# A change to a kernel

A Trainium2 kernel in Tile. Each change is traced through the code before it is run; then its result is given, and at the end why.

## The inputs

From the reference program:

~~~python
D_MODEL = 1024
BATCH = 1
SEQ = 256
DEPTH = 1
CHUNK = 64
N_META = 16
BLOCK = math.gcd(N_META, CHUNK)
N_MIXERS = 2
N_LAYERS_A = (DEPTH + N_MIXERS - 1) // N_MIXERS
N_LAYERS_B = DEPTH // N_MIXERS
EPS = 1e-6
D_FF = 2816
A_HEADS = 8
A_DK = D_MODEL // 2 // A_HEADS
A_DV = D_MODEL // A_HEADS
A_CONV = 4
A_QK = A_HEADS * A_DK
A_V = A_HEADS * A_DV
A_COLS = 2 * A_QK + 2 * A_V + 2 * A_HEADS
B_HEADS = 8
B_DK = 128
B_DV = D_MODEL // B_HEADS
B_F = B_HEADS * B_DK
B_I = B_HEADS * B_DV
B_COLS = 2 * B_F + 2 * B_I
DEPTH_2 = 2
N_A_LAYERS = DEPTH_2 // 2
N_B_LAYERS = DEPTH_2 - N_A_LAYERS
NEG_INF = -1e30
GDN_QK_HEADS = 8
GDN_V_HEADS = 16
GDN_HEAD_DIM = 128
GDN_QK_DIM = GDN_QK_HEADS * GDN_HEAD_DIM
GDN_V_DIM = GDN_V_HEADS * GDN_HEAD_DIM
GDN_CONV_DIM = 2 * GDN_QK_DIM + GDN_V_DIM
GDN_IN_DIM = GDN_CONV_DIM + GDN_V_DIM + 2 * GDN_V_HEADS
GDN_CONV_WIDTH = 4
GDN_CHUNK = 64
SWA_Q_HEADS = 16
SWA_KV_HEADS = 4
SWA_GROUP = SWA_Q_HEADS // SWA_KV_HEADS
SWA_WINDOW = 128
def setup_inputs(seed=0):
    out = dict(first_inputs(seed))
    for name, value in second_inputs(seed + 1).items():
        if name != "x":
            out[name + "_2"] = value
    return out
def setup_inputs(seed=0):
    import zlib
    import numpy as np
    out = dict(_drawn_inputs(seed))
    spreads = {}
    factors = {'a_conv_b': 3.451,
     'a_norm_w_2': 4.205,
     'a_out_norm_w_2': 6.774,
     'kv_norm_w_2': 8.0,
     'b_norm_w_2': 8.0,
     'b_sinks_2': 197.091,
     'ffn_norm_w_2': 4.184,
     'ffn_conv_b_2': 4.063,
     'final_norm_w_2': 22.533,
     'rel_bias_table_2': 3.201}
    for name, (base, spread) in spreads.items():
        noise = np.random.default_rng([zlib.crc32(name.encode()), seed]).standard_normal(out[name].shape)
        drawn = base * np.exp(spread * noise) if base else spread * noise
        out[name] = jnp.asarray(drawn.astype(out[name].dtype))
    for name, factor in factors.items():
        out[name] = (out[name] * factor).astype(out[name].dtype)
    return out
~~~

## The kernel

This version passes the check below. Parts that the changes do not touch are left out, as marked.

~~~python
import math
from contextlib import ExitStack, contextmanager
import numpy as np
import concourse.bass as bass
import concourse.tile as tile
from concourse import mybir
from concourse._compat import with_exitstack
F32 = mybir.dt.float32
F32R = mybir.dt.float32r
I32 = mybir.dt.int32
AF = mybir.ActivationFunctionType
ALU = mybir.AluOpType
# ... lines 13 to 15 left out
D = 1024
KD = 8
NM = 16
SEQ = 256
TT = NM + SEQ
KF = 22
EPS = 1e-6
# ... lines 23 to 30 left out
NCOL = WO_C + 1
# ... lines 32 to 37 left out
class Weave:
# ... lines 39 to 45 left out
    def step(self):
        while self.fillers:
            try:
                r = next(self.fillers[0])
# ... lines 50 to 52 left out
            if r is None:
# ... lines 54 to 57 left out
    def advance(self, c, pool):
        try:
            cost, lat = next(c[1])
# ... lines 61 to 71 left out
    def run(self, conc):
        while self.chains or self.active or self.delayed or self.fillers:
# ... lines 74 to 78 left out
            for pool in (self.delayed, self.active):
                for c in pool:
                    if pick is None and c[0] <= self.now:
                        pick = (c, pool)
            if pick is not None:
# ... lines 84 to 88 left out
def stack_kernel(ctx, tc, w, xt, cols, rows, gw, baw, rel, kc, kb, out, dbg=None, stop=None):
    nc = tc.nc
    V, S, P_, T_ = nc.vector, nc.scalar, nc.gpsimd, nc.tensor
    const = ctx.enter_context(tc.tile_pool(name="const", bufs=1))
    wraw = ctx.enter_context(tc.tile_pool(name="wraw", bufs=4))
    wspl = ctx.enter_context(tc.tile_pool(name="wspl", bufs=5))
    act_p = ctx.enter_context(tc.tile_pool(name="act", bufs=1))
    wk = ctx.enter_context(tc.tile_pool(name="wk", bufs=2))
    sm = ctx.enter_context(tc.tile_pool(name="sm", bufs=2))
    pp = ctx.enter_context(tc.tile_pool(name="pp", bufs=1, space=PSUM))
    rot = [0]
    def ps_mm(tag=None):
        if tag is None:
            rot[0] += 1
            tag = "st" if rot[0] % 3 == 0 else "mm"
        return pp.tile([128, 512], F32, name=tag, tag=tag, bufs=2 if tag == "st" else 4)
    def ps_ax():
# ... lines 106 to 122 stand in the diff
        with tc.tile_pool(name="wx", bufs=3) as pool:
            state["extra"], state["end"] = pool, (first + tiles) // 8
            yield
            state["extra"] = None
    def ahead(hf):
        while state["next"] < NH and state["next"] <= hf:
            load_half(state["next"])
            state["next"] += 1
    def wtile(base, i):
        t = base + i
        hf = t // 8
        ahead(hf + 2)
        hi, lo = state["half"][hf]
        c = (t % 8) * 128
        return hi[:, c:c + 128], lo[:, c:c + 128]
    h = act_p.tile([128, KD, TT], F32, name="h")
    xh = act_p.tile([128, KD, TT], F32R, name="xh")
    xl = act_p.tile([128, KD, TT], F32R, name="xl")
    colt = const.tile([128, NCOL], F32, name="colt")
# ... lines 142 to 150 stand in the diff
    gd_mask = kct[:, K_GD:K_GD + 128]
# ... lines 152 to 158 stand in the diff
        tc.add_manual_dep(then.ins, first.ins.name,
                          mybir.DependencyInfo(mybir.DependencyClass.NoSync, mybir.DependencyReason.DATA),
                          reason="order")
    lastsilu = [None]
    background = []
    def gcol(i, k):
        return colt[:, G_COL + i * 8 + k:G_COL + i * 8 + k + 1]
    def mm3(ps, wt, x, first, last):
        hi, lo = wt
        xhh, xll = x
        T_.matmul(ps, hi, xhh, start=first, stop=False)
        T_.matmul(ps, hi, xll, start=False, stop=False)
        T_.matmul(ps, lo, xhh, start=False, stop=last)
    def proj_m(base, m, kt, rhs, T, tag=None):
        ps = ps_mm(tag)[:, :T]
# ... lines 174 to 180 stand in the diff
            for k in range(kt):
                xhh, xll = rhs(k)
                wts = [wtile(base, j * kt + k) for j in range(group)]
                for j in range(group):
                    T_.matmul(pss[j], wts[j][0], xhh, start=(k == 0), stop=False)
                for j in range(group):
# ... lines 187 to 192 stand in the diff
        for m in range(m, nm):
            evac(m, proj_m(base, m, kt, rhs, T))
    def rsqrt_dve(v, n, pool):
        y = pool.tile([128, n], F32, name="rq_y")
        t = pool.tile([128, n], F32, name="rq_t")
        V.tensor_scalar(out=t.bitcast(I32), in0=v.bitcast(I32), scalar1=1, scalar2=None,
                        op0=ALU.logical_shift_right)
        V.tensor_scalar(out=y.bitcast(I32), in0=t.bitcast(I32), scalar1=-1, scalar2=0x5f3759df,
                        op0=ALU.mult, op1=ALU.add)
        for _ in range(3):
            V.tensor_tensor(out=t, in0=v, in1=y, op=ALU.mult)
            V.tensor_tensor(out=t, in0=t, in1=y, op=ALU.mult)
            V.tensor_scalar(out=t, in0=t, scalar1=-0.5, scalar2=1.5, op0=ALU.mult, op1=ALU.add)
            V.tensor_tensor(out=y, in0=t, in1=y, op=ALU.mult)
        return y
    class Norm:
        def __init__(self, T):
            self.T = T
            self.acc = wk.tile([128, TT], F32, name="acc", tag="acc", bufs=2)
            self.n = 0
        def add(self, src, warm=True):
            a = self.acc[:, :self.T]
            if self.n == 0:
                S.activation(out=a, in_=src, func=AF.Square)
            else:
                sq = wk.tile([128, TT], F32, name="sq", tag="sq", bufs=3)
                S.activation(out=sq[:, :self.T], in_=src, func=AF.Square)
                if self.n < KD - 1:
                    V.tensor_tensor(out=a, in0=a, in1=sq[:, :self.T], op=ALU.add)
                else:
                    self.last = sq
            self.n += 1
# ... lines 225 to 261 stand in the diff
        V.scalar_tensor_tensor(out=xl[:, k, t0:], in0=hk, scalar=gcol(gi, k),
                               in1=xh[:, k, t0:].bitcast(F32), op0=ALU.mult, op1=ALU.subtract)
    def prep_full(k, gi, t0, rb):
        hk = h[:, k, t0:]
        T = TT - t0
        xn = wk.tile([128, TT], F32, name="xn", tag="sq", bufs=3)
        V.scalar_tensor_tensor(out=xn[:, :T], in0=hk, scalar=gcol(gi, k), in1=rb[:, :T],
# ... lines 269 to 274 stand in the diff
        S.copy(dh, src)
        V.tensor_tensor(out=dl, in0=src, in1=dh.bitcast(F32), op=ALU.subtract)
    def done(name):
        if dbg is not None and name in dbg:
            nc.sync.dma_start(out=dbg[name], in_=h)
        return stop == name
    def down(base, kt, rhs, T, t0, post, fin, group=0):
        if post is None:
            def evac(m, ps):
                V.tensor_tensor(out=h[:, m, t0:], in0=ps, in1=h[:, m, t0:], op=ALU.add)
                fin(m)
            proj(base, KD, kt, rhs, T, evac, group)
            return
        gi, half = post
        nrm = Norm(T)
        with tc.tile_pool(name="yg", bufs=1) as yp:
            yg = yp.tile([128, KD, TT], F32, name="yg")
            def evac(m, ps):
# ... lines 293 to 305 stand in the diff
            pend = {}
            def evac(m, ps):
                j = m // 2
                if background and m % 2 == 0:
                    background.pop(0)()
                t = wk.tile([128, TT], F32, name="fu", tag=f"fu{m % 2}", bufs=3 - m % 2)[:, :T]
                if conv is None:
                    V.tensor_tensor(out=t, in0=ps, in1=rb[:, :T], op=ALU.mult)
# ... lines 314 to 319 stand in the diff
                        V.scalar_tensor_tensor(out=t[:, d:], in0=ps[:, :T - d], scalar=wc(2 - d), in1=t[:, d:],
                                               op0=ALU.mult, op1=ALU.add)
                if m % 2 == 0:
                    S.activation(out=t, in_=t, func=AF.Silu)
                    pend[j] = t
                else:
# ... lines 326 to 344 stand in the diff
        if m == KD - 1:
            for k in range(KD):
# ... lines 347 to 353 stand in the diff
        a = pool.tile([128, n], F32, name="lg_a")
        V.scalar_tensor_tensor(out=a, in0=x, scalar=-1.0, in1=x, op0=ALU.mult, op1=ALU.max)
        e = pool.tile([128, n], F32, name="lg_e")
        ins = S.activation(out=e, in_=a, func=AF.Exp, scale=-1.0)
        if dep is not None:
            after(dep, ins)
        V.tensor_scalar(out=a, in0=e, scalar1=2.0, scalar2=None, op0=ALU.add)
        V.reciprocal(a, a)
        y = pool.tile([128, n], F32, name="lg_y")
        V.tensor_tensor(out=y, in0=e, in1=a, op=ALU.mult)
        V.tensor_tensor(out=a, in0=y, in1=y, op=ALU.mult)
        V.tensor_scalar(out=e, in0=a, scalar1=1.0 / 17.0, scalar2=None, op0=ALU.mult)
        for d in (15, 13, 11, 9, 7, 5, 3):
            V.scalar_tensor_tensor(out=e, in0=e, scalar=1.0 / d, in1=a, op0=ALU.add, op1=ALU.mult)
        V.scalar_tensor_tensor(out=e, in0=e, scalar=1.0, in1=y, op0=ALU.add, op1=ALU.mult)
        return e
    n2 = Norm(SEQ)
    def fin(m):
        prep(m, 4, NM)
        if m == KD - 1:
            for k in range(KD):
                n2.add(h[:, k, NM:])
    with tc.tile_pool(name="ml", bufs=1) as mp, tc.tile_pool(name="mw", bufs=2) as mq, more_weights(base, 32 * KD):
        qk = mp.tile([128, 8, TT], F32, name="qk")
        va = mp.tile([128, 3, 8, 130], F32, name="va")
        hh = mp.tile([128, 8, SEQ], F32R, name="mhh")
        hl = mp.tile([128, 8, SEQ], F32R, name="mhl")
# ... lines 381 to 386 left out
        def ev_qk(m, ps):
            c = (4, 5, 6, 7, 0, 1, 2, 3)[m]
            zr = wk.tile([128, TT], F32, name="zr", tag="fu0", bufs=3)
            V.tensor_tensor(out=zr, in0=ps, in1=rb, op=ALU.mult)
            wc = lambda tap: colt[:, AC_W + tap * 8 + c:AC_W + tap * 8 + c + 1]
            y = wk.tile([128, TT], F32, name="cy", tag="fu1", bufs=2)
            S.activation(out=y, in_=zr, func=AF.Identity, scale=wc(3), bias=colt[:, AC_B + c:AC_B + c + 1])
            for d in (1, 2, 3):
                V.scalar_tensor_tensor(out=y[:, d:], in0=zr[:, :TT - d], scalar=wc(3 - d), in1=y[:, d:],
                                       op0=ALU.mult, op1=ALU.add)
            lastsilu[0] = S.activation(out=qk[:, c, :], in_=y, func=AF.Silu)
        def ev_v(m, ps):
            vr = wk.tile([128, TT], F32, name="vr", tag="fu0", bufs=3)
            V.tensor_tensor(out=vr, in0=ps, in1=rb, op=ALU.mult)
            pt = ps_ax()
            T_.transpose(pt[:, 0:128], vr[:, NM:NM + 128], ident)
            T_.transpose(pt[:, 128:256], vr[:, NM + 128:], ident)
            T_.transpose(pt[:16, 256:384], vr[:, 0:NM], ident)
            S.copy(va[:, 1:3, m, 0:128], pt[:, 0:256].rearrange("p (a b) -> p a b", a=2))
            S.copy(va[:16, 0, m, 0:128], pt[:16, 256:384])
        proj(base, 4, KD, xrhs(0), TT, ev_v, group=4)
        def vp(m):
            ev_v(m, proj_m(base, vpos[m], KD, xrhs(0), TT))
        def kqp(m):
            ev_qk(m, proj_m(base, kqpos[m], KD, xrhs(0), TT))
# ... lines 412 to 415 left out
        psg = ps_ax()
        for k in range(KD):
            mm3(psg[:16, :TT], (gwh[:, k, :], gwl[:, k, :]), (xh[:, k, :], xl[:, k, :]), k == 0, k == KD - 1)
        gr = mp.tile([16, TT], F32, name="gr")
        V.tensor_tensor(out=gr, in0=psg[:16, :TT], in1=rb[:16, :], op=ALU.mult)
        kqp(0)
        vp(4)
        pgt = ps_ax()
        for i, (o, n) in enumerate(((0, 128), (NM, 128), (NM + 128, 128))):
            T_.transpose(pgt[:, i * 16:i * 16 + 16], gr[:, o:o + n], ident[:16, :16])
        V.tensor_tensor(out=g_sb, in0=pgt[:, 0:48].rearrange("p (a b) -> p a b", a=3),
                        in1=rowt[:, 0:16].unsqueeze(1).to_broadcast([128, 3, 16]), op=ALU.add)
# ... lines 428 to 432 left out
        V.tensor_scalar(out=fx, in0=fx, scalar1=0.0, scalar2=None, op0=ALU.min)
        V.scalar_tensor_tensor(out=lff, in0=lg, scalar=-2.0, in1=fx, op0=ALU.mult, op1=ALU.add)
        kqp(1)
        vp(5)
        psf = ps_ax()
        T_.matmul(psf[:16, 0:8], tri[:16, :16], lf[:16, 0, :], start=True, stop=True)
        T_.matmul(psf[:, 8:16], tri, lf[:, 1, :], start=True, stop=False)
        T_.matmul(psf[:, 8:16], ones[:16, :], lf[:16, 0, :], start=False, stop=True)
        T_.matmul(psf[:, 16:24], tri, lf[:, 2, :], start=True, stop=False)
        T_.matmul(psf[:, 16:24], ones, lf[:, 1, :], start=False, stop=False)
        T_.matmul(psf[:, 16:24], ones[:16, :], lf[:16, 0, :], start=False, stop=True)
# ... lines 444 to 446 left out
        V.scalar_tensor_tensor(out=G_[:16, 0, :], in0=psf[:16, 0:8], scalar=-1.0, in1=g_sb[:16, 0, 0:8],
                               op0=ALU.mult, op1=ALU.add)
        V.scalar_tensor_tensor(out=G_[:, 1:3, :], in0=psf[:, 8:24].rearrange("p (a b) -> p a b", a=2), scalar=-1.0,
                               in1=g_sb[:, 1:3, 0:8], op0=ALU.mult, op1=ALU.add)
        kqp(2)
        vp(6)
        pst = ps_ax()
# ... lines 454 to 456 left out
        gt = mp.tile([8, TT], F32, name="gt")
        V.tensor_copy(gt, pst[:8, :TT])
        mt = mp.tile([8, TT], F32, name="mt")
        V.tensor_tensor_scan(out=mt, data0=gt, data1=gt, initial=0.0, op0=ALU.max, op1=ALU.max)
        kqp(3)
        vp(7)
        psm = ps_ax()
        for i in range(2):
            T_.transpose(psm[:, i * 8:i * 8 + 8], mt[:, NM + i * 128:NM + i * 128 + 128], ident[:8, :8])
# ... lines 466 to 470 left out
        def sc(hd):
# ... lines 472 to 474 left out
            pa = ps_ax()
            for i in range(2):
                T_.matmul(pa[:, i * 128:i * 128 + 128], M_[:, i, hd:hd + 1].to_broadcast([128, 128]), ident,
                          start=True, stop=True)
            T_.matmul(pa[:16, 256:512], kh[:, 0:NM], qh[:, NM:], start=True, stop=True)
            wx = mq.tile([128, 384], F32, name="wx", tag="wx", bufs=3)
            V.scalar_tensor_tensor(out=wx[:, 0:256], in0=pa[:, 0:256], scalar=G_[:, 1, hd:hd + 1],
                                   in1=ml_mask, op0=ALU.subtract, op1=ALU.max)
            V.scalar_tensor_tensor(out=wx[:, 256:384], in0=pa[:, 128:256], scalar=G_[:, 2, hd:hd + 1],
                                   in1=ml_mask[:, 0:128], op0=ALU.subtract, op1=ALU.max)
            exp_after(S.activation(out=wx, in_=wx, func=AF.Exp, scale=-1.0))
            wm = mq.tile([16, 256], F32, name="wm", tag="wm", bufs=3)
            exp_after(S.activation(out=wm, in_=pa[:16, 0:256], func=AF.Exp, scale=-1.0, bias=G_[:16, 0, hd:hd + 1]))
            pq = ps_mm()
            T_.matmul(pq[:, 0:256], kh[:, NM:NM + 128], qh[:, NM:], start=True, stop=True)
            T_.matmul(pq[:, 256:384], kh[:, NM + 128:], qh[:, NM + 128:], start=True, stop=True)
            V.scalar_tensor_tensor(out=wm, in0=pa[:16, 256:512], scalar=0.125, in1=wm, op0=ALU.mult, op1=ALU.mult)
            V.scalar_tensor_tensor(out=wx, in0=pq[:, 0:384], scalar=0.125, in1=wx, op0=ALU.mult, op1=ALU.mult)
            wms[hd], wxs[hd] = wm, wx
        def num(hd):
# ... lines 495 to 502 left out
            dn = sm.tile([128, 2], F32, name="dn", tag="dn")
# ... lines 504 to 506 left out
            V.reciprocal(dn, dn)
            hb = mq.tile([128, 2, 128], F32, name="hb", tag="hb")
            for i in range(2):
                S.activation(out=hb[:, i, :], in_=pnv[:, i, 0:128], func=AF.Copy, scale=dn[:, i:i + 1])
            pns[hd] = hb
        def fin_head(hd):
            hb = pns.pop(hd)
            pt = ps_ax()
# ... lines 515 to 518 left out
            split(hh[:, hd, :], hl[:, hd, :], y)
        def ogp(m):
            ps = proj_m(base, ogpos[m], KD, xrhs(NM), SEQ)
            t = wk.tile([128, TT], F32, name="ot", tag="fu0", bufs=3)
            V.tensor_tensor(out=t[:, :SEQ], in0=ps, in1=rb[:, NM:], op=ALU.mult)
            og = mq.tile([128, SEQ], F32, name="og", tag="og", bufs=6)
            S.activation(out=og, in_=t[:, :SEQ], func=AF.Tanh, scale=0.5)
# ... lines 526 to 530 left out
        V.tensor_tensor(out=em, in0=F_, in1=M_, op=ALU.add)
        exp_after(S.activation(out=em, in_=em, func=AF.Exp, scale=-1.0))
        V.tensor_scalar(out=em, in0=em, scalar1=2.0, scalar2=None, op0=ALU.mult)
        sc(0)
        sc(1)
        for i in range(8):
            num(i)
            if i % 2 == 0 and i < 8:
                ogp(4 + i // 2)
            if i + 2 < 8:
                sc(i + 2)
            if i:
                fin_head(i - 1)
        fin_head(7)
        base += 24 * KD
        down(base, 8, lambda k: (hh[:, k, :], hl[:, k, :]), SEQ, NM, (3, False), fin, group=4)
# ... lines 547 to 553 stand in the diff
    def zero(i, j):
        nc.gpsimd.dma_start(out=xyd[i][:, 2 * j:2 * j + 2, :].rearrange("p a (b c) -> p (a b) c", c=128),
# ... lines 556 to 568 stand in the diff
            return gp.tile([128, SEQ], F32, name="u1k", tag="u1k", bufs=58)
        def unit_r():
            return gp.tile([128, SEQ], F32R, name="u1k", tag="u1k", bufs=58)
        Vn = gp.tile([128, 2, 16, 128], F32, name="Vn")
        bat = unit()
        nc.gpsimd.dma_start(out=bat, in_=baw.rearrange("p a b -> p (a b)"))
        bah, bal = unit_r(), unit_r()
        split(bah, bal, bat)
        bah = bah.rearrange("p (a b) -> p a b", a=KD)
        bal = bal.rearrange("p (a b) -> p a b", a=KD)
        r16 = [gp.tile([128, 4, 128], F32, name=f"R16_{i}") for i in range(2)]
        for r in r16:
# ... lines 581 to 587 stand in the diff
            for d in (1, 2, 3):
                V.scalar_tensor_tensor(out=y[:, d:], in0=ps[:, :SEQ - d], scalar=wc(3 - d), in1=y[:, d:],
                                       op0=ALU.mult, op1=ALU.add)
# ... lines 591 to 597 stand in the diff
            sq = wk.tile([128, TT], F32, name="sq", tag="sq", bufs=3)
            S.activation(out=sq[:, :SEQ], in_=dst, func=AF.Square)
            fill.later(sumsq(m, sq), 4.5)
        def sumsq(m, sq):
            for i in range(2):
                T_.matmul(pss[:, i * 16 + m:i * 16 + m + 1], sq[:, i * 128:i * 128 + 128], ones[:, 0:1],
                          start=True, stop=True)
            fill.mark("q", m)
            yield 0.43, 0.0
        def qkp(m):
            ps = ps_mm()[:, :SEQ]
            for k in range(KD):
                mm3(ps, wtile(base, m * KD + k), xrhs(NM)(k), k == 0, k == KD - 1)
                yield
            ev_qk(m, ps)
        def vp(m):
            ps = ps_mm(None if m < 8 else "st")[:, :SEQ]
            b0 = base + (128 + m * KD if m < 8 else 192 + (2 + m) * KD)
            for k in range(KD):
                mm3(ps, wtile(b0, k), xrhs(NM)(k), k == 0, k == KD - 1)
                yield
            y = conv4(16 + m, ps)
            if m < 8:
                lastsilu[0] = S.activation(out=y, in_=y, func=AF.Silu)
            else:
                t = wk.tile([128, TT], F32, name="vs", tag="fu1", bufs=2)[:, :SEQ]
                S.activation(out=t, in_=y, func=AF.Tanh, scale=0.5)
# ... lines 625 to 628 left out
        def vt(m, y):
            pt = ps_ax()
            for i in range(2):
                T_.transpose(pt[:, i * 128:i * 128 + 128], y[:, i * 128:i * 128 + 128], ident)
            for i in range(2):
                S.activation(out=Vn[:, i, m, :], in_=pt[:, i * 128:i * 128 + 128], func=AF.Copy,
                             scale=(nk if m < 8 else nkh)[:, i, m // 2:m // 2 + 1])
# ... lines 636 to 639 left out
        def gates():
            psb = ps_ax()
            for k in range(KD):
                mm3(psb[:32, :SEQ], (bah[:, k, :], bal[:, k, :]), xrhs(NM)(k), k == 0, k == KD - 1)
            S.copy(bar, psb[:32, :SEQ])
            yield 2.6, 2.0
            pbt = ps_ax()
# ... lines 647 to 666 left out
        def norms():
            psv = pss[:, 0:32].rearrange("p (a b) -> p a b", a=2)
            V.tensor_scalar(out=ssk, in0=psv[:, :, 0:8], scalar1=EPS, scalar2=None, op0=ALU.add)
            V.tensor_scalar(out=nq2, in0=psv[:, :, 8:16], scalar1=EPS, scalar2=4.0 * 128.0 * EPS,
                            op0=ALU.add, op1=ALU.mult)
            sskf = ssk.rearrange("p a b -> p (a b)")
            rk = rsqrt_dve(sskf, 16, gp)
            V.tensor_tensor(out=nk.rearrange("p a b -> p (a b)"), in0=sskf, in1=rk, op=ALU.mult)
            V.tensor_scalar(out=nkh, in0=nk, scalar1=0.5, scalar2=None, op0=ALU.mult)
            V.reciprocal(rk2.rearrange("p a b -> p (a b)"), sskf)
            fill.mark("n")
            yield 0.0, 0.0
        def gates2():
# ... lines 680 to 688 left out
            ex(out=bt, in_=bab[:, :, 0:16], func=AF.Exp, scale=-1.0)
            btf = bt.rearrange("p a b -> p (a b)")
            V.tensor_scalar(out=btf, in0=btf, scalar1=1.0, scalar2=None, op0=ALU.add)
            V.reciprocal(btf, btf)
# ... lines 693 to 698 left out
            pgc = ps_ax()
            for i in range(2):
                T_.matmul(pgc[:, i * 16:i * 16 + 16], tri, gg[:, i, :], start=True, stop=True)
            T_.matmul(pgc[:, 32:48], ones, gg[:, 0, :], start=True, stop=True)
            V.tensor_copy(gc, pgc[:, 0:32].rearrange("p (a b) -> p a b", a=2))
            V.tensor_tensor(out=gx, in0=pgc[:, 32:48], in1=gc[:, 0, :], op=ALU.subtract)
# ... lines 705 to 710 left out
        def zp(m):
            ps = ps_mm("st")[:, :SEQ]
            b0 = base + 192 + (m if m < 10 else m + 8) * KD
            for k in range(KD):
                mm3(ps, wtile(b0, k), xrhs(NM)(k), k == 0, k == KD - 1)
                yield
            t = wk.tile([128, TT], F32, name="zt", tag="fu1", bufs=2)[:, :SEQ]
            S.activation(out=t, in_=ps, func=AF.Tanh, scale=0.5)
# ... lines 719 to 722 left out
        def stage1(q8):
            kt, qt = kT.pop(q8), qT.pop(q8)
            pk = ps_mm("mm")
            T_.matmul(pk[:, 0:256], kt[:, 0:128], kt, start=True, stop=True)
            T_.matmul(pk[:, 256:384], kt[:, 128:256], kt[:, 128:256], start=True, stop=True)
            pq = ps_mm("mm")
            T_.matmul(pq[:, 0:256], kt[:, 0:128], qt, start=True, stop=True)
            T_.matmul(pq[:, 256:384], kt[:, 128:256], qt[:, 128:256], start=True, stop=True)
            U, A[q8], N21[q8] = [unit(), unit()], [unit(), unit(), unit()], unit()
            for j in range(2):
                vh = 2 * q8 + j
                pg = ps_ax()
# ... lines 735 to 738 left out
                for i in range(2):
                    V.scalar_tensor_tensor(out=dc[:, i * 256:i * 256 + 128], in0=pg[:, i * 128:i * 128 + 128],
                                           scalar=gc[:, i, vh:vh + 1], in1=gd_mask, op0=ALU.subtract, op1=ALU.min)
                ex(out=dc[:, 128:256], in_=pg[:, 128:256], func=AF.Exp, bias=gx[:, vh:vh + 1])
# ... lines 743 to 748 left out
                c0 = 4 * (q8 % 4) + 2 * j
                nc.sync.dma_start(out=ud[q8 // 4][:, c0:c0 + 2, :], in_=U[j])
# ... lines 751 to 760 left out
        def invert(hf):
            B = gp.tile([128, 16, 16], F32, name="B", tag="B", bufs=1)
            for a, src in enumerate(diag(ud[hf], 16)):
# ... lines 764 to 775 left out
            S.copy(Y, X.rearrange("p i j -> p j i"))
            for a, dst in enumerate(diag(xyd[hf], 32)):
# ... lines 778 to 780 left out
        def levels(q8):
            u = [unit(), unit()]
            for j in range(2):
                c0 = 4 * (q8 % 4) + 2 * j
                nc.sync.dma_start(out=u[j], in_=ud[q8 // 4][:, c0:c0 + 2, :])
# ... lines 786 to 793 left out
            def us(g, r0, nr, c0, ncl):
                return u[g // 2][r0:r0 + nr, (g % 2) * 128 + c0:(g % 2) * 128 + c0 + ncl]
# ... lines 796 to 820 left out
            for b in (32, 96):
                S.copy(r32[b:b + 32], pr[b:b + 32, 0:128].rearrange("p (g n) -> p g n", g=4))
# ... lines 823 to 840 left out
            S.copy(r64[64:128], pr[64:128, 0:256].rearrange("p (g n) -> p g n", g=4))
# ... lines 842 to 848 left out
        def solve(q8, Y):
# ... lines 850 to 854 left out
            for j in range(2):
                vh = 2 * q8 + j
                T_.matmul(pw[:, j * 128:j * 128 + 128], Y[:, 2 * j], Vn[:, 0, vh, :], start=True, stop=True)
                S.activation(out=pc[:, 2 * j, :], in_=pw[:, j * 128:j * 128 + 128], func=AF.Copy,
                             scale=cc[:, 0, vh:vh + 1])
# ... lines 860 to 864 left out
            V.tensor_tensor(out=Vn[:, 1, 2 * q8:2 * q8 + 2, :], in0=Vn[:, 1, 2 * q8:2 * q8 + 2, :],
                            in1=pw2[:, 0:256].rearrange("p (a b) -> p a b", a=2), op=ALU.subtract)
            yield 0.43, 1.0
            pw3 = ps_mm("mm")
            for j in range(2):
                vh = 2 * q8 + j
                T_.matmul(pw3[:, j * 128:j * 128 + 128], Y[:, 2 * j + 1], Vn[:, 1, vh, :], start=True, stop=True)
                S.activation(out=pc[:, 2 * j + 1, :], in_=pw3[:, j * 128:j * 128 + 128], func=AF.Copy,
                             scale=cc[:, 1, vh:vh + 1])
            yield 0.43, 1.0
            yield from outp(q8, pc)
        def outp(q8, pc):
            aa = A.pop(q8)
            po = ps_mm("mm")
            ss = sm.tile([128, 4], F32, name="ss", tag="ss")
# ... lines 880 to 890 left out
            rv = sm.tile([128, 4], F32, name="rv", tag="rv")
# ... lines 892 to 895 left out
            ro = rsqrt_dve(rv, 4, sm)
            for g in range(4):
                S.activation(out=ob[g], in_=po[:, g * 128:g * 128 + 128], func=AF.Copy, scale=ro[:, g:g + 1])
# ... lines 899 to 902 left out
            for j in range(2):
# ... lines 904 to 906 left out
                V.scalar_tensor_tensor(out=y, in0=pt[:, j * 256:j * 256 + 256], scalar=colt[:, WO_C:WO_C + 1],
# ... lines 908 to 911 left out
            fill.mark("h", q8)
        base_o = base + 48 * KD
        def op_first():
            pss = [ps_mm("st")[:, :SEQ], ps_mm("st")[:, :SEQ], ps_ax()[:, :SEQ], ps_ax()[:, :SEQ]]
            for k in range(16):
                while ("h", k // 2) not in fill.done:
                    yield ("h", k // 2)
                for j in range(4):
                    mm3(pss[j], wtile(base_o, j * 16 + k), (hhs[k], hls[k]), k == 0, k == 15)
                    yield
            for j in range(4):
# ... lines 923 to 930 stand in the diff
                       ([("g",)], front(0)), ([("s", 0)], invert(0)), ([("s", 0)], front(1)),
                       ([("s", 1), ("i", 0)], invert(1))]
        fill.chains += [([("i", q8 // 4)] + ([("h", q8 - 2)] if q8 > 1 else []), levels(q8)) for q8 in range(8)]
        fill.run(4)
        for m in range(4, KD):
            ev_o(m, proj_m(base_o, m, 16, lambda k: (hhs[k], hls[k]), SEQ))
# ... lines 937 to 955 stand in the diff
        nc.gpsimd.dma_start(out=relt, in_=rel)
        kbt = ap_.tile([33, 384], F32, name="kbt")
        nc.gpsimd.dma_start(out=kbt, in_=kb)
        msk = ap_.tile([16, 384], F32, name="msk")
        nc.gpsimd.dma_start(out=msk, in_=bass.AP(tensor=kb.tensor, offset=kb.offset + 32 * 384,
                                                 ap=[[0, 16], [1, 384]]))
        pb = ps_ax()
        T_.matmul(pb[:16, 0:384], relt, kbt[:32, :], start=True, stop=True)
        bv = ap_.tile([16, 384], F32, name="bv")
        V.tensor_tensor(out=bv, in0=pb[:16, 0:384], in1=msk, op=ALU.add)
        dv_ = dr.tile([128, 16, 384], F32, name="dv_")
# ... lines 967 to 973 left out
        hh = ap_.tile([128, 8, SEQ], F32R, name="ahh")
        hl = ap_.tile([128, 8, SEQ], F32R, name="ahl")
        def ev_kv(m, ps):
            if m < 2:
                V.tensor_tensor(out=kk[:, m, :], in0=ps, in1=rb[:, :SEQ], op=ALU.mult)
            else:
                t = wk.tile([128, TT], F32, name="vtt", tag="fu0", bufs=3)[:, :SEQ]
                S.copy(t, ps)
                pt = ps_ax()
                for i in range(2):
                    T_.transpose(pt[:, i * 128:i * 128 + 128], t[:, i * 128:i * 128 + 128], ident)
                for i in range(2):
                    S.activation(out=vt[:, i, (m - 2) * 128:(m - 2) * 128 + 128], in_=pt[:, i * 128:i * 128 + 128],
                                 func=AF.Copy, scale=rt[:, i:i + 1])
        proj(base, 4, KD, xrhs(NM), SEQ, ev_kv, group=4)
        base += 4 * KD
        for k in range(KD):
            prep(k, 8, NM)
        qts, pts = {}, {}
        def qp(m):
            ps = proj_m(base, m, KD, xrhs(NM), SEQ)
            qt = aq.tile([128, SEQ], F32, name="qt", tag="qt", bufs=2)
            V.tensor_tensor(out=qt, in0=ps, in1=rb[:, :SEQ], op=ALU.mult)
# ... lines 997 to 999 left out
        def sco(m):
            qt = qts.pop(m)
            h0 = hq_of(m, 0)
            mx = sm.tile([128, 2, 2], F32, name="mx", tag="mx")
# ... lines 1004 to 1020 left out
            nm = sm.tile([128, 2, 2], F32, name="nm", tag="nm")
            dn = sm.tile([128, 2, 2], F32, name="adn", tag="adn", bufs=3)
            es = sm.tile([128, 2, 2], F32, name="es", tag="es")
            for hf in range(2):
# ... lines 1025 to 1027 left out
                V.tensor_scalar(out=nm[:, hf, :], in0=mx[:, hf, :], scalar1=sk, scalar2=-1.0,
                                op0=ALU.max, op1=ALU.mult)
                S.activation(out=s[:, 0:128], in_=s[:, 0:128], func=AF.Exp, bias=nm[:, hf, 0:1],
                             accum_out=dn[:, hf, 0:1])
                S.activation(out=s[:, 128:384], in_=s[:, 128:384], func=AF.Exp, bias=nm[:, hf, 1:2],
                             accum_out=dn[:, hf, 1:2])
                S.activation(out=es[:, hf, :], in_=nm[:, hf, :], func=AF.Exp, bias=sk)
            V.tensor_tensor(out=dn, in0=dn, in1=es, op=ALU.add)
            V.reciprocal(dn, dn)
            pts[m] = (ss, dn)
        def pv(m):
            ss, dn = pts.pop(m)
            pTs = []
            for hf in range(2):
                pt = ps_ax()
# ... lines 1043 to 1045 left out
                S.copy(pT, pt[:, 0:384])
# ... lines 1047 to 1062 left out
            px = ps_ax()
            for i in range(2):
                T_.transpose(px[:, i * 128:i * 128 + 128], on[:, i * 128:i * 128 + 128], ident)
            S.copy(hh[:, m, :], px[:, 0:256])
            V.tensor_tensor(out=hl[:, m, :], in0=px[:, 0:256], in1=hh[:, m, :].bitcast(F32), op=ALU.subtract)
        qp(0)
        sco(0)
        qp(1)
        sco(1)
        for m in range(8):
            if m + 2 < 8:
                qp(m + 2)
# ... lines 1075 to 1093 stand in the diff
                               op0=ALU.mult, op1=ALU.mult)
        nc.sync.dma_start(out=out[:, k, :], in_=o)
def _tiles(wm, order):
    k, m = wm.shape
    t = wm.reshape(k // 128, 128, m // 128, 128).transpose(2, 0, 1, 3)
    return t[order].reshape(-1, 128, 128)
def _buckets():
    n = np.arange(128)
    nf = np.maximum(n, 1).astype(np.float32)
    large = 16 + (np.log(nf / np.float32(16)) / np.float32(math.log(8.0)) * np.float32(16)).astype(np.int32)
    return np.where(n < 16, n, np.minimum(large, 31))
def layout(inputs):
    f = lambda n: np.asarray(inputs[n])
    x, meta = f("x"), f("meta_tokens")
    xt = np.concatenate([meta, x[0]], 0).T.reshape(8, 128, TT).transpose(1, 0, 2)
    ff = [m for j in range(KF) for m in (j, KF + j)]
# ... lines 1110 to 1113 left out
    gi = f("a_w_in_2")[0]
# ... lines 1115 to 1117 left out
    parts += [_tiles(gi[:, :6144], [*range(8, 16), *range(8), *range(16, 24), *range(32, 42), *range(24, 32), *range(42, 48)]),
              _tiles(f("a_w_out_2")[0], d8)]
    parts += [_tiles(up[0], ff), _tiles(dn[0], d8)]
    hp = [hh for j in range(4) for hh in (j, 4 + j)] + [hh for j in range(4) for hh in (8 + j, 12 + j)]
    wq = f("b_w_q_2")[0].reshape(D, 16, 64)[:, hp].reshape(D, D)
    wo2 = f("b_w_o_2")[0].reshape(16, 64, D)[hp].reshape(D, D)
# ... lines 1124 to 1133 left out
    col = lambda a: a.reshape(-1, 128).T
# ... lines 1135 to 1140 left out
    cols = np.concatenate(cl, 1)
    rows = np.concatenate([f("a_gate_b")[0], f("a_dt_bias_2")[0], f("a_a_log_2")[0], f("b_sinks_2")[0]])[None]
    gw = ai[:, 3072:].reshape(8, 128, 16).transpose(1, 0, 2)
    baw = gi[:, 6144:].reshape(8, 128, 32).transpose(1, 0, 2)
# ... lines 1145 to 1158 left out
    arrs = {"w": w, "xt": xt, "cols": cols, "rows": rows, "gw": gw, "baw": baw, "rel": f("rel_bias_table_2"),
            "kc": kc, "kb": kb}
    return {n: np.ascontiguousarray(a, dtype=a.dtype) for n, a in arrs.items()}
def kernel(**inputs):
# ... lines 1163 to 1171 left out
    with tile.TileContext(nc) as tc:
        stack_kernel(tc, args["w"], args["xt"], args["cols"], args["rows"], args["gw"], args["baw"], args["rel"],
# ... lines 1174 to 1176 left out
    return np.ascontiguousarray(o.transpose(2, 1, 0).reshape(1, SEQ, D))
~~~

## The check

Each version is built for the chip and then run in the instruction-level simulator with its race detector on. The run must end, and the outputs must be finite and agree with the reference within bounds. A version can fail by a data race, a semaphore race, a deadlock, NaN or inf, wrong values, a read of memory that it has not written, or a refusal by the build. The simulator fills memory that was never written with NaN and refuses most reads of bytes that still belong to an earlier tile. Tile gives a tile its slot at its first write; tiles of one tag take their slots in the order in which the code first writes them, while other ready work may be reordered; a deadlock over slots is found when the kernel is built. The race detector takes semaphore waits and drains, with what follows from them, as order. Queue order serves between TensorE's matmuls and transposes, except in the row-tile case below; on another engine it does not order a compute instruction's write after an earlier compute instruction's read, whatever the distance. It also counts as data races, when nothing orders them, two engines on one PSUM bank and 32-partition quadrant, reads included; two matmuls from different row tiles of one tiling mode into one bank and quadrant; and two Pool instructions in which different Q7 cores both read or both write the same 16 partitions, the cores being counted from each operand's start partition. A wait on an engine's compute instruction covers its earlier compute instructions. Most reads of SBUF or PSUM bytes last written under another tensor's name are refused, padding included.

## Change 1, to the kernel above

~~~diff
--- before.py
+++ after.py
@@ -106,17 +106,20 @@
         return pp.tile([128, 512], F32, name="ax", tag="ax", bufs=2)
     state = {"next": 0, "half": {}, "extra": None, "end": 0}
     NH = 2 * w.shape[0]
-    def load_half(u, eng=None):
-        raw = wraw.tile([128, 1024], F32, name="raw", tag="raw")
-        (eng or nc.sync).dma_start(out=raw, in_=w[u // 2, :, (u % 2) * 1024:(u % 2) * 1024 + 1024])
+    def load_half(u, raw=None):
+        if raw is None:
+            raw = wraw.tile([128, 1024], F32, name="raw", tag="raw")
+            nc.sync.dma_start(out=raw, in_=w[u // 2, :, (u % 2) * 1024:(u % 2) * 1024 + 1024])
         pool = wspl
         if state["extra"] is not None and u < state["end"] and u % 8 in (1, 4, 7):
             pool = state["extra"]
         hi = pool.tile([128, 1024], F32R, name="whi", tag="whi")
-        S.copy(hi[:, 0:512], raw[:, 0:512])
-        S.copy(hi[:, 512:], raw[:, 512:])
         lo = pool.tile([128, 1024], F32R, name="wlo", tag="wlo")
-        V.tensor_tensor(out=lo, in0=raw, in1=hi.bitcast(F32), op=ALU.subtract)
+        for c in ((0, 512), (512, 1024)):
+            S.copy(hi[:, c[0]:c[1]], raw[:, c[0]:c[1]])
+        for c in ((0, 512), (512, 1024)) if u == 0 else ((0, 1024),):
+            V.tensor_tensor(out=lo[:, c[0]:c[1]], in0=raw[:, c[0]:c[1]], in1=hi[:, c[0]:c[1]].bitcast(F32),
+                            op=ALU.subtract)
         state["half"][u] = (hi, lo)
     @contextmanager
     def more_weights(first, tiles):
@@ -142,9 +145,13 @@
     kct = const.tile([128, NKC], F32, name="kct")
     rowt = const.tile([128, 64], F32, name="rowt")
     nc.sync.dma_start(out=h[:, 0:2, :], in_=xt[:, 0:2, :])
-    nc.sync.dma_start(out=colt[:, 0:96], in_=cols[:, 0:96])
-    for k in range(2, KD, 2):
-        nc.sync.dma_start(out=h[:, k:k + 2, :], in_=xt[:, k:k + 2, :])
+    nc.scalar.dma_start(out=colt[:, 0:96], in_=cols[:, 0:96])
+    raw0 = wraw.tile([128, 1024], F32, name="raw", tag="raw")
+    nc.sync.dma_start(out=raw0[:, 0:512], in_=w[0, :, 0:512])
+    nc.sync.dma_start(out=h[:, 2:4, :], in_=xt[:, 2:4, :])
+    nc.sync.dma_start(out=raw0[:, 512:], in_=w[0, :, 512:1024])
+    nc.sync.dma_start(out=h[:, 4:6, :], in_=xt[:, 4:6, :])
+    nc.sync.dma_start(out=h[:, 6:8, :], in_=xt[:, 6:8, :])
     ident = kct[:, K_ID:K_ID + 128]
     tri = kct[:, K_TRI:K_TRI + 128]
     ml_mask = kct[:, K_ML:K_ML + 256]
@@ -152,7 +159,8 @@
     ones = const.tile([128, 128], F32, name="ones")
     V.memset(ones, 1.0)
     epsc = const.tile([128, 2], F32, name="epsc")
-    V.memset(epsc, EPS)
+    V.memset(epsc[:, 0:1], EPS)
+    V.memset(epsc[:, 1:2], 4.0 * EPS)
     dm0 = const.tile([128, 1], F32, name="dm0")
     S.activation(out=dm0, in_=epsc[:, 0:1], func=AF.Silu)
     def after(first, then):
@@ -174,7 +182,7 @@
         for k in range(kt):
             mm3(ps, wtile(base, m * kt + k), rhs(k), k == 0, k == kt - 1)
         return ps
-    def proj(base, nm, kt, rhs, T, evac, group=0):
+    def proj(base, nm, kt, rhs, T, evac, group=0, mid=None):
         m = 0
         if group:
             pss = [ps_mm()[:, :T] for _ in range(group)]
@@ -187,6 +195,8 @@
                     T_.matmul(pss[j], wts[j][1], xhh, start=False, stop=False)
                 for j in range(group):
                     T_.matmul(pss[j], wts[j][0], xll, start=False, stop=(k == kt - 1))
+            if mid is not None:
+                mid()
             for j in range(group):
                 evac(j, pss[j])
             m = group
@@ -225,37 +235,45 @@
             if self.n == 4 and warm:
                 d = sm.tile([128, 1], F32, name="dmy", tag="dmy")
                 S.activation(out=d, in_=a[:, 0:1], func=AF.Sqrt)
-        def finish(self, half=False, act=True):
+        def columns(self, act=True):
             T = self.T
             offs = (0, NM, NM + 128) if T == TT else (0, 128)
             n = len(offs)
-            c = 4.0 if half else 1.0
             sd = sm.tile([128, 3], F32, name="sd", tag="sd")
             pa = ps_ax()
             for i, o in enumerate(offs):
                 T_.matmul(pa[:, i:i + 1], self.acc[:, o:o + 128], ones[:, 0:1], start=True, stop=True)
-            V.tensor_scalar(out=sd[:, :n], in0=pa[:, :n], scalar1=c / D, scalar2=c * EPS,
-                            op0=ALU.mult, op1=ALU.add)
+            V.tensor_scalar(out=sd[:, :n], in0=pa[:, :n], scalar1=1.0 / D, scalar2=EPS, op0=ALU.mult, op1=ALU.add)
             ps = ps_ax()
             for i, o in enumerate(offs):
                 T_.matmul(ps[:, i:i + 1], self.last[:, o:o + 128], ones[:, 0:1], start=True, stop=True)
-            V.scalar_tensor_tensor(out=sd[:, :n], in0=ps[:, :n], scalar=c / D, in1=sd[:, :n],
+            V.scalar_tensor_tensor(out=sd[:, :n], in0=ps[:, :n], scalar=1.0 / D, in1=sd[:, :n],
                                    op0=ALU.mult, op1=ALU.add)
-            if act:
-                S.activation(out=sd[:, :n], in_=sd[:, :n], func=AF.Sqrt)
-                rt = sm.tile([128, 3], F32, name="rt", tag="rt", bufs=3)
-                V.reciprocal(rt[:, :n], sd[:, :n])
-            else:
-                rt = rsqrt_dve(sd[:, :n], n, sm)
+            if not act:
+                return rsqrt_dve(sd[:, :n], n, sm)
+            S.activation(out=sd[:, :n], in_=sd[:, :n], func=AF.Sqrt)
+            rt = sm.tile([128, 3], F32, name="rt", tag="rt", bufs=3)
+            V.reciprocal(rt[:, :n], sd[:, :n])
+            return rt
+        def spread(self, rt):
             pb = ps_ax()
-            for i, o in enumerate(offs):
-                wd = NM if (T == TT and i == 0) else 128
+            for i, (o, wd) in enumerate(((0, NM), (NM, 128), (NM + 128, 128))):
                 T_.matmul(pb[:, o:o + wd], rt[:, i:i + 1].to_broadcast([128, 128]), ident[:, :wd],
                           start=True, stop=True)
             rb = wk.tile([128, TT], F32, name="rb", tag="rb", bufs=2)
-            S.copy(rb[:, :T], pb[:, :T])
-            self.pb = pb
-            return rt, rb
+            S.copy(rb, pb[:, :TT])
+            return rb
+        def finish(self, half=False):
+            T = self.T
+            c = 4.0 if half else 1.0
+            ps = ps_ax()[:, :T]
+            T_.matmul(ps, ones, self.acc[:, :T], start=True, stop=False)
+            T_.matmul(ps, ones, self.last[:, :T], start=False, stop=True)
+            sd = wk.tile([128, TT], F32, name="sd", tag="sq", bufs=3)[:, :T]
+            S.activation(out=sd, in_=ps, func=AF.Sqrt, scale=c / D, bias=epsc[:, int(half):int(half) + 1])
+            rb = wk.tile([128, TT], F32, name="rb", tag="rb", bufs=2)
+            V.reciprocal(rb[:, :T], sd)
+            return rb
     def prep(k, gi, t0):
         hk = h[:, k, t0:]
         S.activation(out=xh[:, k, t0:], in_=hk, func=AF.Identity, scale=gcol(gi, k))
@@ -269,6 +287,9 @@
                                op0=ALU.mult, op1=ALU.mult)
         S.copy(xh[:, k, t0:], xn[:, :T])
         V.tensor_tensor(out=xl[:, k, t0:], in0=xn[:, :T], in1=xh[:, k, t0:].bitcast(F32), op=ALU.subtract)
+    def rescale(gi, t0, rb):
+        for k in range(KD):
+            prep_full(k, gi, t0, rb)
     def xrhs(t0):
         return lambda k: (xh[:, k, t0:], xl[:, k, t0:])
     def split(dh, dl, src):
@@ -293,13 +314,13 @@
                 nrm.add(ps)
                 S.activation(out=yg[:, m, :T], in_=ps, func=AF.Identity, scale=gcol(gi, m))
             proj(base, KD, kt, rhs, T, evac, group)
-            _, rb = nrm.finish(half)
+            rb = nrm.finish(half)
             for m in range(KD):
                 t = wk.tile([128, TT], F32, name="t1", tag="t1", bufs=2)
-                V.tensor_tensor(out=t[:, :T], in0=yg[:, m, :T], in1=(nrm.pb if m < 2 else rb)[:, :T], op=ALU.mult)
+                V.tensor_tensor(out=t[:, :T], in0=yg[:, m, :T], in1=rb[:, :T], op=ALU.mult)
                 V.tensor_tensor(out=h[:, m, t0:], in0=h[:, m, t0:], in1=t[:, :T], op=ALU.add)
                 fin(m)
-    def ffn(base, T, t0, rb, conv, post, fin, group=4):
+    def ffn(base, T, t0, rb, conv, post, fin, group=4, gi=None):
         with tc.tile_pool(name="hid", bufs=1) as hp, more_weights(base, 66 * KD):
             hh = hp.tile([128, KF, T], F32R, name="hh")
             hl = hp.tile([128, KF, T], F32R, name="hl")
@@ -314,6 +335,10 @@
                 else:
                     c = j + KF * (m % 2)
                     wc = lambda tap: colt[:, FC_W + conv * 132 + tap * 44 + c:FC_W + conv * 132 + tap * 44 + c + 1]
+                    if m < group:
+                        zr = wk.tile([128, TT], F32, name="zr", tag="sq", bufs=3)[:, :T]
+                        V.tensor_tensor(out=zr, in0=ps, in1=rb[:, :T], op=ALU.mult)
+                        ps = zr
                     S.activation(out=t, in_=ps, func=AF.Identity, scale=wc(2),
                                  bias=colt[:, FC_B + conv * 44 + c:FC_B + conv * 44 + c + 1])
                     for d in (1, 2):
@@ -326,19 +351,23 @@
                     s = pend.pop(j)
                     V.tensor_tensor(out=t, in0=s, in1=t, op=ALU.mult)
                     split(hh[:, j, :], hl[:, j, :], t)
-            proj(base, 2 * KF, KD, xrhs(t0), T, evac, group=group)
+            proj(base, 2 * KF, KD, xrhs(t0), T, evac, group=group, mid=None if gi is None else lambda: rescale(gi, t0, rb))
             down(base + 2 * KF * KD, KF, lambda k: (hh[:, k, :], hl[:, k, :]), T, t0, post, fin)
     base = 0
     n0 = Norm(TT)
-    for k in range(KD):
+    prep(0, 0, 0)
+    prep(1, 0, 0)
+    load_half(0, raw0)
+    state["next"] = 1
+    for k in range(2, KD):
         prep(k, 0, 0)
-    ahead(0)
+    ahead(2)
     nc.sync.dma_start(out=kct, in_=kc)
-    nc.gpsimd.dma_start(out=colt[:, 96:], in_=cols[:, 96:])
     nc.gpsimd.dma_start(out=rowt, in_=bass.AP(tensor=rows.tensor, offset=rows.offset, ap=[[0, 128], [1, 64]]))
     for k in range(KD):
         n0.add(h[:, k, :], warm=False)
-    _, rb = n0.finish(act=False)
+    nc.sync.dma_start(out=colt[:, 96:], in_=cols[:, 96:])
+    rb = n0.spread(n0.columns(act=False))
     n1 = Norm(TT)
     def fin(m):
         prep(m, 2, 0)
@@ -347,7 +376,7 @@
                 n1.add(h[:, k, :])
     ffn(base, TT, 0, rb, None, (1, True), fin, group=0)
     base += 66 * KD
-    rt, rb = n1.finish()
+    rb = n1.finish()
     if done("ffn1"):
         return
     def lnsig(x, n, pool, dep=None):
@@ -547,7 +576,7 @@
         base += 8 * KD
     if done("ml"):
         return
-    _, rb = n2.finish()
+    rb = n2.finish()
     gdr = ctx.enter_context(tc.tile_pool(name="gdr", bufs=1, space=DRAM))
     ud = [gdr.tile([128, 16, 128], F32, name=f"ud{i}") for i in range(2)]
     xyd = [gdr.tile([128, 16, 256], F32, name=f"xyd{i}") for i in range(2)]
@@ -556,13 +585,16 @@
                             in_=ml_mask[:, 128:256].unsqueeze(1).to_broadcast([128, 4, 128]))
     background[:] = [lambda i=i, j=j: zero(i, j) for i in range(2) for j in range(8)]
     n3 = Norm(SEQ)
-    ffn(base, SEQ, NM, rb, None, (5, True), lambda m: n3.add(h[:, m, NM:]))
+    def fin(m):
+        prep(m, 6, NM)
+        if m == KD - 1:
+            for k in range(KD):
+                n3.add(h[:, k, NM:])
+    ffn(base, SEQ, NM, rb, None, (5, True), fin)
     base += 66 * KD
     if done("ffn2"):
         return
-    rt, rb = n3.finish()
-    for k in range(KD):
-        prep_full(k, 6, NM, rb)
+    rb = n3.finish()
     n4 = Norm(SEQ)
     with tc.tile_pool(name="gd", bufs=1) as gp, tc.tile_pool(name="gw", bufs=2) as gq:
         def unit():
@@ -581,7 +613,11 @@
             P_.memset(r, 0.0)
         pss = ps_mm("mm")
         qT, kT = {}, {}
-        def conv4(c, ps):
+        def conv4(c, ps, scaled=True):
+            if not scaled:
+                zr = wk.tile([128, TT], F32, name="zr", tag="sq", bufs=3)[:, :SEQ]
+                V.tensor_tensor(out=zr, in0=ps, in1=rb[:, :SEQ], op=ALU.mult)
+                ps = zr
             wc = lambda tap: colt[:, GC_W + tap * 32 + c:GC_W + tap * 32 + c + 1]
             y = wk.tile([128, TT], F32, name="gy", tag="fu0", bufs=3)[:, :SEQ]
             S.activation(out=y, in_=ps, func=AF.Copy, scale=wc(3))
@@ -591,7 +627,7 @@
             return y
         fill = Weave(pe=0.32)
         def ev_qk(m, ps):
-            y = conv4((m + 8) % 16, ps)
+            y = conv4((m + 8) % 16, ps, m >= 4)
             dst = unit()
             (kT if m < 8 else qT)[m % 8] = dst
             lastsilu[0] = S.activation(out=dst, in_=y, func=AF.Silu)
@@ -923,8 +959,9 @@
                 ev_o(j, pss[j])
         def ev_o(m, ps):
             V.tensor_tensor(out=h[:, m, NM:], in0=ps, in1=h[:, m, NM:], op=ALU.add)
+            prep(m, 9, NM)
             n4.add(h[:, m, NM:])
-        proj(base, 4, KD, xrhs(NM), SEQ, ev_qk, group=4)
+        proj(base, 4, KD, xrhs(NM), SEQ, ev_qk, group=4, mid=lambda: rescale(6, NM, rb))
         fill.fillers = [qkp(m) for m in range(4, 16)] + [vp(m) for m in range(8)] + [zp(m) for m in range(10)]
         fill.fillers += [vp(m) for m in range(8, 16)] + [zp(m) for m in range(10, 16)] + [op_first()]
         fill.chains = [([], gates()), ([("q", m) for m in range(16)], norms()), ([("v7",), ("b",)], gates2()),
@@ -937,19 +974,21 @@
         base += 64 * KD
     if done("gdn"):
         return
-    _, rb = n4.finish()
-    for k in range(KD):
-        prep_full(k, 9, NM, rb)
+    rb = n4.finish()
     n5 = Norm(SEQ)
     def fin(m):
         prep(m, 7, NM)
         n5.add(h[:, m, NM:])
-    ffn(base, SEQ, NM, None, 0, None, fin)
+    ffn(base, SEQ, NM, rb, 0, None, fin, gi=9)
     base += 66 * KD
     if done("ffn3"):
         return
-    rt, rb = n5.finish()
+    rb = n5.finish()
+    rt = n5.columns()
     n6 = Norm(SEQ)
+    def fin(m):
+        prep(m, 10, NM)
+        n6.add(h[:, m, NM:])
     with more_weights(base, 20 * KD), tc.tile_pool(name="at", bufs=1) as ap_, tc.tile_pool(name="aw", bufs=2) as aq, \
             tc.tile_pool(name="dr", bufs=1, space=DRAM) as dr:
         relt = ap_.tile([32, 16], F32, name="relt")
@@ -1075,19 +1114,17 @@
                 sco(m + 2)
             pv(m)
         base += 8 * KD
-        down(base, 8, lambda k: (hh[:, k, :], hl[:, k, :]), SEQ, NM, None, lambda m: n6.add(h[:, m, NM:]), group=4)
+        down(base, 8, lambda k: (hh[:, k, :], hl[:, k, :]), SEQ, NM, None, fin, group=4)
         base += 8 * KD
     if done("attn"):
         return
-    _, rb = n6.finish()
-    for k in range(KD):
-        prep_full(k, 10, NM, rb)
+    rb = n6.finish()
     n7 = Norm(SEQ)
-    ffn(base, SEQ, NM, None, 1, None, lambda m: n7.add(h[:, m, NM:]))
+    ffn(base, SEQ, NM, rb, 1, None, lambda m: n7.add(h[:, m, NM:]), gi=10)
     base += 66 * KD
     if done("ffn4"):
         return
-    _, rb = n7.finish()
+    rb = n7.finish()
     for k in range(KD):
         o = wk.tile([128, TT], F32, name="o", tag="sq", bufs=3)[:, :SEQ]
         V.scalar_tensor_tensor(out=o, in0=h[:, k, NM:], scalar=gcol(11, k), in1=rb[:, :SEQ],
~~~

### Trace

1. The hunks in order.
- `load_half`: optional `raw`; `hi` and `lo` both allocated first; `lo` written in two pieces for u=0.
- Opening DMAs: `colt[:, 0:96]` on the scalar queue; `raw0` (tag raw) filled in two halves; `h` loads reordered.
- `epsc`: column 1 becomes 4·EPS.
- `proj`: `mid` hook between group matmuls and evacuations.
- `Norm`: `finish` becomes `columns`, `spread`, and a new `finish` using ones-matmuls into one ax bank, `sd` in tag sq, `rb` by reciprocal.
- `rescale`: `prep_full` over 8 k.
- `down`: `nrm.pb` dropped. `ffn`: `gi`, and `zr` (tag sq) for m < group with conv.
- Start: `prep` 0,1, `load_half(0, raw0)`, then `ahead(2)`; late `colt` DMA on sync.
- n1, n2, n3 take one result; ffn2's `fin` does prep 6; `conv4` gets `scaled`; `ev_o` does prep 9; ffn3 and ffn4 take `rb, gi`; n5 also calls `columns`; attention's `fin` does prep 10.

2. First weights. Is every byte of `raw0` written before use? Columns 0:512 and 512:1024 come from `w[0, :, 0:512]` and `w[0, :, 512:1024]`, the same bytes as u=0 formerly. `hi` is covered by two copies, `lo` by (0,512),(512,1024). `state["next"] = 1` prevents a second load; `ahead(2)` loads 1 and 2. Half 1 now sits in wspl, since `extra` is None. ffn1 has group=0, so the live window is hf..hf+2, three halves of five slots. Half 3 waits for nothing unreleased. Closed.

3. `colt`, `h`. Columns 0:96 are issued before `prep(0, 0, 0)`; columns 96: are issued before the ffn begins. `h` pieces 0:2, 2:4, 4:6, 6:8 cover all eight. All are tracked dependencies.

4. New `finish`. `T_.matmul(ps, ones, self.acc[:, :T], start=True...)` yields in all 128 rows the sum over partitions; the second adds `self.last`. Width is 256 or 272 fp32, below 512, one bank. The group is start then stop in a fresh ax tile. `acc` holds squares 0..6 and `last` the seventh. Sqrt(c/D·sum + bias) with bias EPS or 4·EPS matches the old `c * EPS`; the reciprocal gives 1/(2·rms) for half. ScalarE may read PSUM, and bias is a [128,1] operand. Both `epsc` columns are written by memsets; `dm0` reads only column 0. Other users of `epsc[:, 1:2]` are not printed.

5. Slots in `finish`. `last` holds one sq slot, `sd` takes another; three exist. For n5, `columns` reads `self.last` after `sd` exists: two slots held, still fine. `acc` has two slots, and n6 writes its first one later. `rt[:, 0:2]` for `ev_kv` comes from `columns` with offsets (0,128). `spread` is called only with n0, T=272: widths 16,128,128 fill 0..272.

6. Do the deferred scales match? ffn3: `ev_o` writes xh = g9·h unscaled; group matmuls m=0..3 use it; `mid` then overwrites xh with the scaled form; evacuations 0..3 compute `zr = ps*rb` before conv; m=4..43 use scaled xh and no factor. `mid` stands after the k=7 matmuls and before the evacuations, and Tile orders the overwrite after those reads. ffn4 is the same with g10, written by `fin` in attention's `down`, whose matmuls read `hh`, `hl`. The conv taps and bias act on normalised values in both branches. ffn2 has conv None, so `t = ps*rb` for all m, no `gi`. Consistent.

7. GDN. ffn2's `fin` writes g6·h only in the down phase, after all up matmuls in code order. `conv4(..., m >= 4)` scales m=0..3 only; `qkp`, `vp`, `zp`, `gates` are emitted in `fill.run`, after `rescale(6, NM, rb)`. `ev_o` overwrites xh(m) from the last filler, after all of these. `rb` is rebound only after the block. Values agree.

8. Tag sq in GDN: can it deadlock? `sq` tiles 0..3 are read by `sumsq`, deferred through `fill.later`, after four `ev_qk` calls. Order of first writes is zr0, sq0, zr1, sq1, zr2, sq2, zr3, sq3 on three slots. zr0 A, sq0 B, zr1 C, sq1 A, zr2 C, sq2 C once zr2 is consumed. Now sq0, sq1, sq2 fill all slots and zr3 waits for `sumsq(0)`. Previously sq3 waited in this way; now ps3 and y3 are also held.

9. Does `sumsq(0)` depend on zr3? It reads sq0 and `ones`, and makes the first write of GDN's `pss`, tag mm, four slots. Code before it in `fill.run`: 4.5/0.32 is about 14 filler steps at most, so qkp(4) complete and part of qkp(5), fewer if `gates` advances the clock. Their evacuation waits behind y3 in tag fu0, so ps3, ps(4), ps(5) stay held. Three consecutive `ps_mm()` calls include exactly one "st". So mm has two held plus `pss`: three of four. Even with a further tile held, at most three mm plus `pss` fits. ps0..ps2 are released by zr0..zr2. `sumsq(0)` is ready, frees B, zr3 proceeds, then sq3 takes a freed slot. The middle lines of `Weave.run` are not printed, but no cycle appears.

10. ffn3 and ffn4 zr in sq: consumers are the conv ops of the same evacuation, no deferred reader. `rescale` tiles xn are consumed at once. In code order one of them is live at a time. The reciprocal and Sqrt write existing-sized tiles, so space does not grow.

11. Dropped `rt` of n1 and n3: the printed mLSTM and GDN lines use only `rb`; the visible reader of `rt` is `ev_kv`, served by `columns`. `self.pb` had its one printed reader removed in `down`.

12. Weighing. No printed line gives a wrong factor, an unwritten read or unordered access. The riskiest new access is zr3 in the three-slot sq tag, closed by `sumsq(0)` needing only sq0, `ones` and a fourth mm slot that remains free. The forecast is that the version passes, with residual doubt over that slot chain and omitted lines.

Verdict before the run: it passes the check (chance of passing: 80 in 100).

### Result

The version passed the check.

## Why change 1 passed

A near version read memory that it had not written, or went out of bounds:

~~~text
RuntimeError: Attempt to read data for sbuf tensor h_76 (id: 6) accessed memory that's uninitialized
~~~

From that version to this one:

~~~diff
--- before.py
+++ after.py
@@ -107,22 +107,15 @@
     state = {"next": 0, "half": {}, "extra": None, "end": 0}
     NH = 2 * w.shape[0]
-    def load_half(u):
-        raw = wraw.tile([128, 1024], F32, name="raw", tag="raw")
-        c0 = (u % 2) * 1024
-        if u == 0:
-            nc.sync.dma_start(out=raw[:, 0:512], in_=w[0, :, 0:512])
-            nc.sync.dma_start(out=h[:, 2:4, :], in_=xt[:, 2:4, :])
-            nc.sync.dma_start(out=raw[:, 512:], in_=w[0, :, 512:1024])
-            nc.sync.dma_start(out=h[:, 4:6, :], in_=xt[:, 4:6, :])
-            nc.sync.dma_start(out=h[:, 6:8, :], in_=xt[:, 6:8, :])
-        else:
-            nc.sync.dma_start(out=raw, in_=w[u // 2, :, c0:c0 + 1024])
+    def load_half(u, raw=None):
+        if raw is None:
+            raw = wraw.tile([128, 1024], F32, name="raw", tag="raw")
+            nc.sync.dma_start(out=raw, in_=w[u // 2, :, (u % 2) * 1024:(u % 2) * 1024 + 1024])
         pool = wspl
         if state["extra"] is not None and u < state["end"] and u % 8 in (1, 4, 7):
             pool = state["extra"]
         hi = pool.tile([128, 1024], F32R, name="whi", tag="whi")
-        S.copy(hi[:, 0:512], raw[:, 0:512])
-        S.copy(hi[:, 512:], raw[:, 512:])
         lo = pool.tile([128, 1024], F32R, name="wlo", tag="wlo")
+        for c in ((0, 512), (512, 1024)):
+            S.copy(hi[:, c[0]:c[1]], raw[:, c[0]:c[1]])
         for c in ((0, 512), (512, 1024)) if u == 0 else ((0, 1024),):
             V.tensor_tensor(out=lo[:, c[0]:c[1]], in0=raw[:, c[0]:c[1]], in1=hi[:, c[0]:c[1]].bitcast(F32),
@@ -154,4 +147,10 @@
     nc.sync.dma_start(out=h[:, 0:2, :], in_=xt[:, 0:2, :])
     nc.scalar.dma_start(out=colt[:, 0:96], in_=cols[:, 0:96])
+    raw0 = wraw.tile([128, 1024], F32, name="raw", tag="raw")
+    nc.sync.dma_start(out=raw0[:, 0:512], in_=w[0, :, 0:512])
+    nc.sync.dma_start(out=h[:, 2:4, :], in_=xt[:, 2:4, :])
+    nc.sync.dma_start(out=raw0[:, 512:], in_=w[0, :, 512:1024])
+    nc.sync.dma_start(out=h[:, 4:6, :], in_=xt[:, 4:6, :])
+    nc.sync.dma_start(out=h[:, 6:8, :], in_=xt[:, 6:8, :])
     ident = kct[:, K_ID:K_ID + 128]
     tri = kct[:, K_TRI:K_TRI + 128]
@@ -357,12 +356,16 @@
     base = 0
     n0 = Norm(TT)
-    for k in range(KD):
+    prep(0, 0, 0)
+    prep(1, 0, 0)
+    load_half(0, raw0)
+    state["next"] = 1
+    for k in range(2, KD):
         prep(k, 0, 0)
-    ahead(0)
+    ahead(2)
     nc.sync.dma_start(out=kct, in_=kc)
-    nc.gpsimd.dma_start(out=colt[:, 96:], in_=cols[:, 96:])
     nc.gpsimd.dma_start(out=rowt, in_=bass.AP(tensor=rows.tensor, offset=rows.offset, ap=[[0, 128], [1, 64]]))
     for k in range(KD):
         n0.add(h[:, k, :], warm=False)
+    nc.sync.dma_start(out=colt[:, 96:], in_=cols[:, 96:])
     rb = n0.spread(n0.columns(act=False))
     n1 = Norm(TT)
~~~

The place that could most easily break is the start-up reordering. `prep(k, 0, 0)` reads `h[:, k, t0:]`, and each slice must already have its load in program order.

In the near version, `h[:, 2:4, :]`, `h[:, 4:6, :]` and `h[:, 6:8, :]` were loaded only inside `load_half`, under `if u == 0`. The start-up code ran `for k in range(KD): prep(k, 0, 0)` first and called `ahead(0)` afterwards. `prep` for k=2 to 7 therefore preceded the writes. Tile tracks dependencies as instructions are issued, so it could not make an earlier read wait for a later-written load. The message names the tensor: `sbuf tensor h_76 ... uninitialized`. It does not name the reader; `prep(2, 0, 0)` is the likely first one.

In the passing version all four `h` DMAs stand beside the `raw0` loads, before any `prep`. `load_half(0, raw0)` may then sit between `prep(1, 0, 0)` and the loop over `range(2, KD)`, because it only splits weights. `state["next"] = 1` keeps `ahead(2)` from loading half 0 again.

The deciding rule, that a read must follow its write in the traced code, comes from the message and the code order.

On a chip. No chip run of this version is shown, and a pass in the simulator leaves that open.

The trace in hindsight. Step 3 touches the deciding place: it lists the four `h` pieces that cover all eight slices. It says "tracked dependencies" but never states that those DMAs precede `prep(2, 0, 0)`, which is the point the near version got wrong, so the closure is incomplete.

Step 4 is loose in "`last` the seventh". `add` sends squares 0 to 6 to `acc`, so `last` holds square 7, the eighth; the sum is still complete.

Step 8 is false in "now ps3 and y3 are also held". `y3` is first written by the activation that reads `zr3`, so it holds no slot while `zr3` waits; only `ps3` is extra.

Step 9 rests partly on the left-out lines of `Weave`, and step 11 on left-out mLSTM lines. The pass settles that neither the sq-tag wait nor a missing `rt` breaks this build.

To carry over. When opening loads are interleaved with weight loads or moved into a helper, check in traced code order that every slice's DMA is issued before the first instruction that reads the slice.
